# A change to a kernel

A Trainium2 kernel in Tile. Each change is traced through the code before it is run; then its result is given, and at the end why.

## The inputs

From the reference program:

~~~python
D_MODEL = 1024
BATCH = 1
SEQ = 256
DEPTH = 2
MIX_W = D_MODEL // 4
N_BRANCH = 4
CHUNK = 64
EPS = 1e-6
ROPE_BASE = 10000.0
CONV_K = 4
RET_HEADS = 4
RET_DK = MIX_W // RET_HEADS
RET_DV = MIX_W // RET_HEADS
SSD_HEADS = 4
SSD_P = MIX_W // SSD_HEADS
SSD_N = 128
SSD_GROUPS = 2
SSD_CONV_CH = MIX_W + 2 * SSD_GROUPS * SSD_N
GLA_HEADS = 4
GLA_DK = MIX_W // (2 * GLA_HEADS)
GLA_DV = MIX_W // GLA_HEADS
GLA_RANK = 16
GLA_TAU = 16.0
ML_HEADS = 4
ML_DK = MIX_W // ML_HEADS
ML_DV = MIX_W // ML_HEADS
D_FF = 2816
N_EXPERTS = 8
TOP_K = 2
EXPERT_FF = 2816
IN_SIZES = (
    MIX_W, MIX_W, MIX_W, MIX_W,
    MIX_W, SSD_CONV_CH, SSD_HEADS,
    GLA_HEADS * GLA_DK, GLA_HEADS * GLA_DK, MIX_W, MIX_W, GLA_RANK,
    2 * MIX_W, MIX_W, MIX_W, ML_HEADS, ML_HEADS,
    N_BRANCH * D_MODEL,
)
IN_COLS = sum(IN_SIZES)
kernel_name = 'hybrid_parallel_mixers_moe'
~~~

The reference program's inputs, by name, type and shape:

~~~text
x: float32 [1, 256, 1024]
mix_norm_g: float32 [2, 1024]
w_in: float32 [2, 1024, 7964]
ret_norm_g: float32 [2, 256]
ssd_conv_w: float32 [2, 4, 768]
ssd_conv_b: float32 [2, 768]
ssd_dt_bias: float32 [2, 4]
ssd_a_log: float32 [2, 4]
ssd_d: float32 [2, 4]
ssd_norm_g: float32 [2, 256]
gla_w_alpha: float32 [2, 16, 128]
gla_b_alpha: float32 [2, 128]
gla_norm_g: float32 [2, 256]
ml_conv_w: float32 [2, 4, 512]
ml_conv_b: float32 [2, 512]
ml_b_i: float32 [2, 4]
ml_b_f: float32 [2, 4]
ml_norm_g: float32 [2, 256]
w_branch: float32 [2, 4, 256, 1024]
w_out: float32 [2, 1024, 1024]
ffn_norm_g: float32 [2, 1024]
ffn_w1: float32 [1, 1024, 2816]
ffn_w3: float32 [1, 1024, 2816]
ffn_w2: float32 [1, 2816, 1024]
router_w: float32 [1, 1024, 8]
moe_w1: float32 [1, 8, 1024, 2816]
moe_w3: float32 [1, 8, 1024, 2816]
moe_w2: float32 [1, 8, 2816, 1024]
final_norm_g: float32 [1024]
~~~

## The kernel

This version passes the check below. Parts that the changes do not touch are left out, as marked.

~~~python
from collections import deque
from contextlib import ExitStack
import numpy as np
import concourse.bass as bass
import concourse.tile as tile
from concourse import mybir
from concourse._compat import with_exitstack
F32 = mybir.dt.float32
F32R = mybir.dt.float32r
I32 = mybir.dt.int32
BF16 = mybir.dt.bfloat16
U32 = mybir.dt.uint32
AF = mybir.ActivationFunctionType
OP = mybir.AluOpType
AX = mybir.AxisListType
PSUM = bass.MemoryType.PSUM
P = 128
D = 1024
S = 256
L = 2
KT = D // P
MW = 256
FF = 2816
NE = 8
EPS = 1e-6
BIG = 1e30
C_RQ, C_RK, C_RV, C_RG = 0, 256, 512, 768
# ... lines 28 to 38 stand in the diff
    f32 = np.float32
    half = 32
    inv = (10000.0 ** (-np.arange(half, dtype=np.float64) / half)).astype(f32)
    ang = np.arange(S, dtype=f32)[:, None] * inv[None, :]
    cos = np.cos(ang.astype(np.float64)).T
    sin = np.sin(ang.astype(np.float64)).T
    cols = {}
    cols["ident"] = np.eye(P)
# ... lines 47 to 56 left out
    cols["ones"] = np.ones((P, P))
    m = np.where(j > i, BIG, 0.0)
    cols["posmask"] = np.concatenate([m, np.zeros((P, P)), m], 1)
    cols["iota"] = np.tile(np.arange(P)[None, :], (P, 1))
# ... lines 61 to 73 left out
    order = ("ident", "iota", "tris", "ones", "tri", "hmask", "posmask", "gmask", "cos", "sin", "perm", "decay")
    offs, at = {}, 0
    for k in order:
        v = cols[k]
        offs[k] = (at, v.shape[1])
        at += v.shape[1]
# ... lines 80 to 82 left out
def _bcast(ap, dims):
    return bass.AP(tensor=ap.tensor, offset=ap.offset, ap=[[0, P]] + dims)
WARM = 10
ORDERED = {mybir.EngineType.DVE, mybir.EngineType.Activation}
class Load:
    def __init__(self, src, shape, use, axis=0, extra=None):
# ... lines 89 to 97 stand in the diff
    def step(self, now):
        try:
            n = next(self.gen)
            self.due = now + (1500 * n if n else 700)
        except StopIteration:
            self.done = True
class Trunk:
    def __init__(self, ctx, tc, a, out):
# ... lines 106 to 118 stand in the diff
        self.mixc = mixc
        self.mixk = mixc.tile([P, C_ARRAY.shape[1] - C_KEEP], F32, name="mixk")
        self.free, self.debt = deque("A"), 0
        self.n, self.now, self.active = 0, 0, []
    def num(self):
        self.n += 1
        return self.n
    def psum(self, shape=(P, 512)):
        return self.ps.tile(list(shape), F32, tag="ps", name=f"ps{self.num()}")
    def c(self, name):
        o, n = C_OFFS[name]
        return self.keep[:, o:o + n] if o < C_KEEP else self.mixk[:, o - C_KEEP:o - C_KEEP + n]
    def block(self, name, dt=F32):
        return self.wst.tile([P, 2048], dt, tag="blk", bufs=BLOCKS, name=f"{name}{self.num()}")
    def chunks(self, n, kind="A"):
        if n > 0:
            self.free.extend(kind * n)
        for _ in range(-n):
            if self.free:
                self.free.pop()
            else:
# ... lines 140 to 151 stand in the diff
                self.debt -= 1
            else:
                self.free.append(ld.kind)
        def prepare(n):
            fetch()
            while len(cut) < min(n, len(halves)):
                ld, i = halves[len(cut)]
                cut.append(self.cut(ld, i))
                if i == 1:
                    back(ld)
                fetch()
        at = 0
        self.prepare = lambda n: prepare(at + n)
        for e in plan:
            if isinstance(e, Side):
                self.spawn(e)
            elif isinstance(e, Load):
                for i in range(2):
                    prepare(at + AHEAD + 1)
                    e.use(i, *cut[at])
                    cut[at] = None
# ... lines 173 to 181 stand in the diff
            else:
                e()
        while self.active:
            self.tick(True)
    def spawn(self, sd):
        self.active.append(sd)
        sd.step(self.now)
    def tick(self, force=False):
        for sd in list(self.active):
            if not sd.done and (force or sd.due <= self.now):
                sd.step(self.now)
        self.active = [sd for sd in self.active if not sd.done]
    def finish(self, sd):
        for _ in range(1000):
            if sd.done:
                return
# ... lines 198 to 209 stand in the diff
        a, b = ld.shape
        if ld.axis == 0:
            a //= 2
            src = ld.raw[:, i * a:(i + 1) * a]
        else:
            b //= 2
            src = ld.raw[:, :, i * b:(i + 1) * b]
        more = 28 if ld.extra is not None else 0
        w = b + more
        parts = []
        for k in ("hi", "lo"):
            t = self.parts.tile([P, HALF], F32R, tag=k, bufs=SPL, name=f"{k}{self.num()}")
            parts.append(t[:, :a * w].rearrange("p (a b) -> p a b", a=a))
        hi, lo = parts
        nc = self.nc
        self.split(hi[:, :, :b], lo[:, :, :b], src)
        if more:
            self.split(hi[:, :, b:], lo[:, :, b:], self.narrow[ld.extra][:, i * a:(i + 1) * a])
        return hi, lo
    def split(self, hi, lo, src):
# ... lines 230 to 239 left out
    def tiles(self, outs, stats, movs, start, stop):
        for g, (a, b) in enumerate(zip(stats, movs)):
            gs = slice(SUB * g, SUB * g + SUB)
            ins = self.nc.tensor.matmul(outs[gs], a, b, start=start, stop=stop, tile_position=(0, SUB * g))
            self.tc.keep_in_program_order(ins)
        self.now += max(200, movs[0].free_size() * 1.676)
        self.tick()
    def warm(self, n):
        nc = self.nc
        pt = self.psum()
        for _ in range(n):
# ... lines 251 to 270 left out
    def load_gain(self, name, l, queue=None):
        src = self.a[name]
        if len(src.shape) == 2:
            src = src[l]
# ... lines 275 to 277 left out
    def load_tables(self):
# ... lines 279 to 282 left out
        rows = self.mixc.tile([102, P], F32, name="rows")
# ... lines 284 to 294 left out
        self.rows = rows
# ... lines 296 to 300 left out
    def load_narrow(self, l):
        raw = self.mixc.tile([P, KT, 28], F32, tag="narrow", bufs=1, name=f"narrow{l}")
# ... lines 303 to 311 left out
        pt = self.psum()
        nc.tensor.transpose(pt[:, :102], self.rows, self.c("ident")[:102, :102])
# ... lines 314 to 321 left out
        self.nc.scalar.activation(self.hg, self.hg, AF.Copy, scale=0.25)
    def rsqrt(self, out, ss, n):
        nc = self.nc
        sh = list(ss.shape)
# ... lines 326 to 340 left out
    def norm(self, gain, h=None):
        nc = self.nc
        n = self.num()
        if h is None:
            h = self.block("h").rearrange("p (a d) -> p a d", a=2)
        for t in range(2):
            s = self.act.tile([P, 1], F32, tag="s", bufs=2, name=f"s{t}_{n}")
            r = self.act.tile([P, 1], F32, tag="rstd", bufs=2, name=f"rstd{t}_{n}")
            nc.vector.tensor_add(s, self.ss[:, t, 0:1], self.ss[:, t, 1:2])
            self.rsqrt(r, s, D)
            for u in range(2):
                us = slice(u * 512, (u + 1) * 512)
                nc.vector.scalar_tensor_tensor(h[:, t, us], self.x[:, t, us], r, gain[:, us], op0=OP.mult, op1=OP.mult)
        return h
# ... lines 355 to 361 left out
                    self.nc.tensor.transpose(pt[:, k], h[:, t, (q + k) * P:(q + k + 1) * P], self.c("ident"))
# ... lines 363 to 368 left out
    def w_cols(self, w, c0, n, k0=0, k1=KT):
        return w.rearrange("(k p) c -> p k c", p=P)[:, k0:k1, c0:c0 + n]
    def proj_cm(self, w, c0, hT, done):
        st = {}
        def use(u, wh, wl):
            if u == 0:
                st["pt"] = self.psum((P, 2, S))
            hi, lo = hT()
            for k in range(KT):
                self.mm3(st["pt"][:, u], wh[:, k], wl[:, k], hi[:, k], lo[:, k], k == 0, k == KT - 1)
            if u == 1:
                done(st.pop("pt"))
        return [Load(self.w_cols(w, c0, 256), (KT, 256), use, axis=1)]
    def proj_tm(self, w, c0, hT, done):
        st = {}
        def use(k0, i, wh, wl):
            if k0 + i == 0:
                st["pt"] = [self.psum(), self.psum()]
            hi, lo = hT()
            for t in range(2):
                sl = slice(t * P, (t + 1) * P)
                for k in range(2):
                    kk = k0 + 2 * i + k
                    self.mm3(st["pt"][t], hi[:, kk, sl], lo[:, kk, sl], wh[:, k], wl[:, k], kk == 0, kk == KT - 1)
            if k0 + 2 * i == KT - 2:
                done(st.pop("pt"))
# ... lines 395 to 397 left out
        self.nc.tensor.transpose(out, col.to_broadcast([P, P]), self.c("ident"))
    def rows_of(self, col, hh):
        pt = self.psum()
# ... lines 401 to 403 left out
    def decays(self, rows, cols):
        nc = self.nc
        d = self.mo.tile([P, 384], F32, tag="dec", bufs=2, name=f"dec_{self.num()}")
        pm = self.c("posmask")
        nc.vector.scalar_tensor_tensor(d[:, :256], rows, cols[0], pm[:, :256], op0=OP.subtract, op1=OP.add)
        nc.vector.scalar_tensor_tensor(d[:, 256:], rows[:, P:], cols[1], pm[:, 256:], op0=OP.subtract, op1=OP.add)
        nc.scalar.activation(d, d, AF.Exp, scale=-1.0)
# ... lines 411 to 413 left out
        pt = self.psum()
# ... lines 415 to 424 left out
    def head_norm(self, y, o, gs, scale=None):
# ... lines 426 to 433 left out
        nc.vector.tensor_reduce(ss, sq, axis=AX.X, op=OP.add)
# ... lines 435 to 465 left out
    def mixers(self, l):
        nc, a, tc = self.nc, self.a, self.tc
        w = a["w_in"][l]
        ident = self.c("ident")
        G = {}
        plan = []
        add = plan.append
        T = lambda shape, name, bufs=1, dt=F32, tag=None: G["mp"].tile(
            list(shape), dt, tag=tag or name, bufs=bufs, name=f"{name}{l}")
        gs_tile = lambda name: T((P, 2, MW), name, 2, tag="gs")
# ... lines 476 to 490 left out
            G["mp"] = G["si"].enter_context(tc.tile_pool(name=f"mix{l}", bufs=1))
# ... lines 492 to 640 left out
            def go():
                yield 1
                G["gqk"] = gqk = T((P, 2, S), "gqk")
                nc.scalar.activation(gqk[:, 0], pt[:, 0], AF.Copy, scale=32.0 ** -0.5)
                nc.vector.tensor_copy(gqk[:, 1], pt[:, 1])
            add_side("gqk", go())
        def gla_scores():
            yield from wait("gqk")
# ... lines 649 to 664 left out
            yield from wait("gv")
# ... lines 666 to 738 left out
                    G["gs" + name] = gs = gs_tile("gs" + name)
# ... lines 740 to 759 left out
                def go():
                    if b0 == 0:
                        G["mqk"] = cm_tile("mqk", 4)
                    yield 1
                    yield from self.conv(pt, b0, 60 + l * 16, 92 + l * 4, 4, G["mqk"])
                add_side(f"mqk{b0}", go())
            return done
        def mlstm():
            for n in ("narrow", "mqk0", "mqk2"):
                yield from wait(n)
            cc, mcol, em, mqk = G["cc"], G["mcol"], G["em"], G["mqk"]
            yield from wait("mv")
# ... lines 772 to 775 left out
            for hh in range(4):
                rows = self.rows_of(mcol, hh)
                r0 = 64 * (hh % 2)
                sc = self.scores(mqk[r0:r0 + 64, 2 + hh // 2], mqk[r0:r0 + 64, hh // 2])
# ... lines 780 to 800 left out
        def ssd_conv(b0):
            def done(pt):
                def go():
                    if b0 == 0:
                        G["xbc"] = cm_tile("xbc", 6)
                    yield 1
                    yield from self.conv(pt, b0, l * 24, 48 + l * 6, 6, G["xbc"])
                add_side(f"xbc{b0}", go())
            return done
        def ssd():
            for n in ("narrow", "xbc0"):
                yield from wait(n)
# ... lines 813 to 823 left out
            for n in ("xbc2", "xbc4"):
                yield from wait(n)
            o, late = out_tile(), None
            for g in range(2):
                sc = self.scores(xbc[:, 2 + g], xbc[:, 4 + g])
                for hh in (2 * g, 2 * g + 1):
                    rows = self.rows_of(cum, hh)
# ... lines 831 to 857 left out
        def rotary(b):
            def done(pt):
                def go():
# ... lines 861 to 878 left out
        def retention():
            for n in ("rqk0", "rqk2"):
                yield from wait(n)
            rr, dec = G["rr"], self.c("decay")
            yield from wait("rv")
            o, late = out_tile(), None
            for hh in range(4):
                r0 = 64 * (hh % 2)
                sc = self.scores(rr[r0:r0 + 64, 2 + hh // 2], rr[r0:r0 + 64, hh // 2])
# ... lines 888 to 901 left out
        def need(*names):
            def go():
                for n in names:
                    self.finish(sides[n])
            add(go)
        gates = {}
        def gate(n, kb):
            def done(pt):
                def go():
                    yield 1
                    gates[n, kb] = g = self.mo.tile([P, 2, S], F32, tag="gate", bufs=GATES, name=f"gate{l}_{n}_{kb}")
                    nc.scalar.activation(g, pt, AF.Tanh, scale=0.5)
# ... lines 914 to 918 left out
        def branch(kb):
            def use(q, wh, wl):
# ... lines 921 to 924 left out
                yh, yl = G["yh"], G["yl"]
# ... lines 926 to 933 left out
                def go():
                    m = G["me"].tile([P, 4, S], F32, tag="m", bufs=2, name=f"m{l}_{kb}_{q}")
                    yield 1
                    for n2 in range(2):
                        for n in (2 * n2, 2 * n2 + 1):
                            nc.vector.scalar_tensor_tensor(m[:, n], gates[n, kb][:, q], 1.0, pts[n2][:, n % 2],
                                                           op0=OP.add, op1=OP.mult)
                    nc.gpsimd.tensor_tensor(m[:, 0:2], m[:, 0:2], m[:, 2:4], op=OP.add)
                    nc.gpsimd.tensor_tensor(m[:, 0], m[:, 0], m[:, 1], op=OP.add)
                    yield 1
                    self.split(G["mh"][:, kb + q], G["ml"][:, kb + q], m[:, 0])
# ... lines 945 to 972 left out
        for b in (0, 2):
            plan += self.proj_cm(w, C_MQK + b * P, hT, ml_conv(b))
# ... lines 975 to 977 left out
        plan += self.proj_tm(w, C_MV, hT, values("m", 3, "ml"))
        plan += self.proj_cm(w, C_GQ, hT, gla_qk)
        plan += self.proj_tm(w, C_GV, hT, values("g", 2, "silu"))
        need("ssd")
        for b in (0, 2):
            plan += self.proj_cm(w, C_RQ + b * P, hT, rotary(b))
        spawn("ret", retention)
        plan += self.proj_tm(w, C_RV, hT, values("r", 0, "silu"))
        plan += gate_loads(0)
        add(to_merge)
        add(branch(0))
# ... lines 989 to 996 stand in the diff
            add(lambda: self.chunks(-1))
        add(end)
        return plan
    def residual_loads(self, aT, w, before):
        wv = w.rearrange("(k p) d -> p k d", p=P)
        st = {}
        def use(c, k0, i, wh, wl):
            if c == 0:
                before(k0 + 2 * i)
            if k0 + i == 0:
                st[c] = [self.psum() for _ in range(2)]
            ah, al = aT()
            for t in range(2):
                sl = slice(t * P, (t + 1) * P)
                for k in range(2):
                    kk = k0 + 2 * i + k
                    self.mm3(st[c][t], ah[:, kk, sl], al[:, kk, sl], wh[:, k], wl[:, k], kk == 0, kk == KT - 1)
            if k0 + 2 * i == KT - 2:
                def go():
                    if c == 0:
                        yield 1
                    for t in range(2):
                        self.add_x(t, c, st[c][t])
# ... lines 1020 to 1022 left out
    def ffn(self, l):
        nc, a, tc = self.nc, self.a, self.tc
        w1, w3, w2 = a["ffn_w1"][l // 2], a["ffn_w3"][l // 2], a["ffn_w2"][l // 2]
        w2v = w2.rearrange("(f p) d -> p f d", p=P)
        NF = FF // 256
        G, plan, gch = {}, [], {}
        hT = lambda: G["hT"]
        def begin():
            G["so"] = ExitStack()
            G["fp"] = G["so"].enter_context(tc.tile_pool(name=f"ffn{l}", bufs=2))
# ... lines 1033 to 1036 left out
        def up(f):
            got = []
            def done(pt):
# ... lines 1040 to 1042 left out
                def go():
                    yield 1
                    tiles = [G["fp"].tile([P, 2, S], dt, tag=n, name=f"{n}{l}_{f}")
                             for n, dt in (("g", F32), ("gh", F32R), ("gl", F32R))]
                    g, gh, gl = tiles
                    nc.scalar.activation(g, got[0], AF.Silu)
                    nc.vector.tensor_mul(g, g, got[1])
                    yield 0
                    self.split(gh, gl, g)
                    G[f] = gh, gl
# ... lines 1053 to 1055 left out
        def down(f):
            def use(u, wh, wl):
                self.finish(gch[f])
                if f == 0 and u == 0:
                    G["acc"] = [[self.psum() for _ in range(2)] for _ in range(2)]
                gh, gl = G[f]
                for t in range(2):
                    sl = slice(t * P, (t + 1) * P)
                    for c in range(2):
                        cs = slice(c * 512, (c + 1) * 512)
                        self.mm3(G["acc"][t][c], gh[:, u, sl], gl[:, u, sl], wh[:, 0, cs], wl[:, 0, cs],
                                 f == 0 and u == 0, f == NF - 1 and u == 1)
            return Load(w2v[:, 2 * f:2 * f + 2], (2, D), use)
# ... lines 1069 to 1073 left out
        plan.append(begin)
        for f in range(NF):
            plan += up(f)
            if f:
                plan.append(down(f - 1))
        plan.append(down(NF - 1))
        plan.append(end)
        return plan
    def route(self, l):
        nc, a = self.nc, self.a
        ident = self.c("ident")
# ... lines 1085 to 1091 stand in the diff
        self.turned(h, lambda q, t, pt: nc.scalar.activation(hT[:, q, t], pt, AF.Copy))
        self.rows_in_parts(h)
        nc.scalar.dma_start(self.kept.rearrange("p (a d) -> p a d", a=2), h)
        pl = self.psum()
        lg = T((P, 2, NE), "lg")
        for t in range(2):
            for k in range(KT):
                nc.tensor.matmul(pl[:, t * NE:(t + 1) * NE], hT[:, k, t * P:(t + 1) * P], self.rw[:, k],
                                 start=k == 0, stop=k == KT - 1)
        nc.vector.tensor_copy(lg, pl[:, :2 * NE].rearrange("p (t e) -> p t e", t=2))
        self.warm(6)
        iota = self.c("iota")
        io = iota[:, None, :NE].to_broadcast([P, 2, NE])
        io8 = T((P, 2, NE), "io8")
        nc.vector.tensor_scalar(io8, io, -float(NE), None, op0=OP.add)
        tb = lambda ap: ap[:, :, None].to_broadcast([P, 2, NE])
        tops, ohs = [], []
        cur = lg
        for r in range(2):
            m, i_ = T((P, 2), f"m{r}"), T((P, 2), f"i{r}")
            c, oh = T((P, 2, NE), f"c{r}"), T((P, 2, NE), f"oh{r}")
            nc.vector.tensor_reduce(m, cur, axis=AX.X, op=OP.max)
            nc.vector.tensor_tensor(c, cur, tb(m), op=OP.is_equal)
            nc.vector.tensor_mul(c, c, io8)
            nc.vector.tensor_reduce(i_, c, axis=AX.X, op=OP.min)
            nc.vector.tensor_tensor(oh, io8, tb(i_), op=OP.is_equal)
            if r == 0:
                cur = T((P, 2, NE), "lg2")
                nc.vector.scalar_tensor_tensor(cur, oh, -3e38, lg, op0=OP.mult, op1=OP.add)
            tops.append(m)
            ohs.append(oh)
        sel_ = T((P, 2, NE), "sel", F32R)
        sel = sel_.bitcast(F32)
        nc.vector.tensor_add(sel_, ohs[0], ohs[1])
        pk = self.psum()
        tris, ones = self.ranks[:, :P], self.ranks[:, P:]
        pv = [pk[:, i * NE:(i + 1) * NE] for i in range(3)]
        nc.tensor.matmul(pv[0], tris, sel_[:, 0], start=True, stop=True)
        nc.tensor.matmul(pv[1], ones, sel_[:, 0], start=True, stop=False)
        nc.tensor.matmul(pv[1], tris, sel_[:, 1], start=False, stop=True)
        self.slot = slot = T((P, 2, NE), "slot")
# ... lines 1133 to 1145 stand in the diff
            nc.scalar.activation(e2, e2, AF.Exp)
            pool.tensor_scalar(gw[:, 0], e2, 1.0, None, op0=OP.add)
            nc.vector.reciprocal(gw[:, 0], gw[:, 0])
            pool.tensor_tensor(gw[:, 1], gw[:, 0], e2, op=OP.mult)
            self.gate = gate = T((P, 2, NE), "gate")
            for r in range(2):
                pool.tensor_tensor(ohs[r], ohs[r], tb(gw[:, r]), op=OP.mult)
# ... lines 1153 to 1305 stand in the diff
                    nc.vector.tensor_add(xs, pt, xs)
                    if last:
                        self.squares(t, c)
        def go(name, s, gen):
            st[name, s] = sd = Side(gen)
            self.spawn(sd)
# ... lines 1312 to 1351 stand in the diff
                us = slice(u * 512, (u + 1) * 512)
                queue.dma_start(ov[:, t, us], y[:, t, us])
@with_exitstack
def trunk(ctx, tc, a, out):
    t = Trunk(ctx, tc, a, out)
    plan = [t.load_x, "fetch", lambda: t.load_narrow(0), lambda: t.chunks(2), "fetch", t.load_tables]
    for l in range(L):
        plan += t.mixers(l)
        if l == 0:
            plan.append(lambda: t.load_narrow(1))
        if l % 2 == 0:
            plan += t.ffn(l)
        else:
            plan += t.moe(l)
    t.run(plan)
    t.moe_rest(L - 1)
# ... lines 1368 to 1387 left out
~~~

## The check

Each version is built for the chip and then run in the instruction-level simulator with its race detector on. The run must end, and the outputs must be finite and agree with the reference within bounds. A version can fail by a data race, a semaphore race, a deadlock, NaN or inf, wrong values, a read of memory that it has not written, or a refusal by the build. The simulator fills memory that was never written with NaN and refuses most reads of bytes that still belong to an earlier tile. Tile gives a tile its slot at its first write; tiles of one tag take their slots in the order in which the code first writes them, while other ready work may be reordered; a deadlock over slots is found when the kernel is built.

## Change 1, to the kernel above

~~~diff
--- before.py
+++ after.py
@@ -28,11 +28,16 @@
 C_SZ, C_XBC, C_DT = 1024, 1280, 2048
 C_GQ, C_GK, C_GV, C_GR, C_GA = 2052, 2180, 2308, 2564, 2820
 C_MQK, C_MV, C_MO, C_MI, C_MF, C_GATE = 2836, 3348, 3604, 3860, 3864, 3868
-SPL, AHEAD, GATES, BLOCKS, MORE = 4, 2, 5, 10, 1
+SPL, AHEAD, GATES, BLOCKS = 4, 2, 5, 10
 HALF = 4 * 284
-SUB, CAP, TEAM = 32, 96, 4
+SUB, CAP, TEAM, FULL = 32, 64, 4, 2
 SLOTS = CAP * TEAM
 ROUNDS = SLOTS // P
+WIDE = SLOTS + FULL * SUB
+TEAMS = NE // TEAM
+PASSES = S // CAP
+WEIGHTS = 5
+GS = 5
 COLS = ((0, 1024), (1024, 1024), (2048, 768))
 LEVELS = (128, 64, 32, 16, 8, 4, 2, 1)
 def _constants():
@@ -89,9 +94,8 @@
         self.src, self.shape, self.use, self.axis, self.extra = src, shape, use, axis, extra
         self.raw = None
 class Step:
-    def __init__(self, srcs, shape, use):
-        self.use = use
-        self.parts = [Load(src, shape, None) for src in srcs]
+    def __init__(self, src, n, use):
+        self.src, self.n, self.use = src, n, use
 class Side:
     def __init__(self, gen):
         self.gen, self.due, self.done = gen, 0, False
@@ -106,13 +110,13 @@
         self.ctx, self.tc, self.nc, self.a, self.out = ctx, tc, tc.nc, a, out
         pool = lambda name, **kw: ctx.enter_context(tc.tile_pool(name=name, **kw))
         self.const = pool("const", bufs=1)
-        self.wst = pool("wst", bufs=1)
         self.ps = pool("ps", bufs=8, space=PSUM)
         self.act = pool("act", bufs=1)
         self.x = self.const.tile([P, 2, D], F32, name="x")
         self.ss = self.const.tile([P, 2, 2], F32, name="ss")
         self.keep = self.const.tile([P, C_KEEP], F32, name="keep")
         self.cutting = ExitStack()
+        self.wst = self.cutting.enter_context(tc.tile_pool(name="wst", bufs=1))
         self.parts = self.cutting.enter_context(tc.tile_pool(name="parts", bufs=1))
         self.mixed = ExitStack()
         mixc = self.mixed.enter_context(tc.tile_pool(name="mixc", bufs=1))
@@ -140,12 +144,15 @@
                 self.debt += 1
     def run(self, plan):
         cuts = [e for e in plan if isinstance(e, Load)]
-        loads = [ld for e in plan for ld in ([e] if isinstance(e, Load) else e.parts if isinstance(e, Step) else [])]
+        loads = [e for e in plan if isinstance(e, (Load, Step))]
         halves = [(ld, i) for ld in cuts for i in range(2)]
         cut, fetched = [], [0]
         def fetch():
             while fetched[0] < len(loads) and self.free:
-                self.fetch(loads[fetched[0]], self.free.popleft())
+                ld = loads[fetched[0]]
+                if isinstance(ld, Step) != (self.free[0] == "W"):
+                    break
+                self.fetch(ld, self.free.popleft())
                 fetched[0] += 1
         def back(ld):
             if self.debt:
@@ -173,9 +180,8 @@
                     at += 1
             elif isinstance(e, Step):
                 fetch()
-                e.use([ld.raw for ld in e.parts])
-                for ld in e.parts:
-                    back(ld)
+                e.use(e.raw)
+                back(e)
                 fetch()
             elif e == "fetch":
                 fetch()
@@ -198,12 +204,14 @@
             self.tick(True)
         raise RuntimeError("a chain does not end")
     def fetch(self, ld, kind):
+        ld.kind = kind
+        if kind == "W":
+            raw = self.quads.tile([P, TEAM, 1024], F32, tag="quad", bufs=WEIGHTS, name=f"quad{self.num()}")
+            ld.raw = raw[:, :, :ld.n]
+            self.nc.sync.dma_start(ld.raw, ld.src)
+            return
         a, b = ld.shape
-        ld.kind = kind
-        if kind == "A":
-            raw = self.block("raw")
-        else:
-            raw = self.more.tile([P, 2048], F32, tag="raw", bufs=MORE, name=f"raw{self.num()}")
+        raw = self.block("raw")
         ld.raw = raw[:, :a * b].rearrange("p (a b) -> p a b", a=a)
         self.nc.sync.dma_start(ld.raw, ld.src)
     def cut(self, ld, i):
@@ -989,8 +997,6 @@
         for kb in range(2, KT, 2):
             plan += gate_loads(kb)
             add(branch(kb))
-        if l == L - 1:
-            add(lambda: self.chunks(4))
         plan += self.residual_loads(lambda: (G["mh"], G["ml"]), a["w_out"][l], lambda k: need_now(
             f"merge{k}_0", f"merge{k}_1"))
         if l < L - 1:
@@ -1085,7 +1091,7 @@
         mp = self.mp
         T = lambda shape, name, dt=F32: mp.tile(list(shape), dt, tag=name, name=name)
         self.warm(WARM)
-        early = lambda n: mp.tile([P, 8, SLOTS], F32, tag="gT", bufs=3, name=n).rearrange("p a b -> p (a b)")[:, :2048]
+        early = lambda n: mp.tile([P, 8, WIDE], F32, tag="gT", bufs=3, name=n).rearrange("p a b -> p (a b)")[:, :2048]
         h = self.norm(self.gains["ffn_norm_g", l], early("h_moe").rearrange("p (a d) -> p a d", a=2))
         self.load_gain("final_norm_g", 0)
         hT = early("hT_moe").rearrange("p (k s) -> p k s", k=KT)
@@ -1133,13 +1139,44 @@
         nc.vector.scalar_tensor_tensor(slot, pk[:, :2 * NE].rearrange("p (t e) -> p t e", t=2), 1.0, sel,
                                        op0=OP.add, op1=OP.mult)
         nc.vector.tensor_scalar(slot, slot, -1.0, None, op0=OP.add)
+        def share(n, count):
+            sh = {}
+            TT = lambda shape, name, dt=F32: mp.tile(list(shape), dt, tag=f"{name}_{n}", name=f"{name}_{n}")
+            v = nc.vector
+            big, pre = TT((P, NE), "big"), TT((P, NE), "pre")
+            v.tensor_scalar(big, count, float(CAP), None, op0=OP.is_gt)
+            b4, p4 = [t_.rearrange("p (s e) -> p s e", s=TEAMS) for t_ in (big, pre)]
+            nc.gpsimd.memset(p4[:, :, 0:1], 0.0)
+            v.tensor_copy(p4[:, :, 1:2], b4[:, :, 0:1])
+            for i in range(2, TEAM):
+                v.tensor_add(p4[:, :, i:i + 1], p4[:, :, i - 1:i], b4[:, :, i - 1:i])
+            sh["of"] = of = TT((P, FULL, NE), "of")
+            for j in range(FULL):
+                v.scalar_tensor_tensor(of[:, j], pre, float(j), big, op0=OP.is_equal, op1=OP.mult)
+            def rest():
+                who, wi = TT((P, FULL, TEAMS, TEAM), "who"), TT((P, FULL * TEAMS), "wi")
+                for j in range(FULL):
+                    v.tensor_tensor(who[:, j], of[:, j].rearrange("p (s e) -> p s e", s=TEAMS),
+                                    iota[:, None, :TEAM].to_broadcast([P, TEAMS, TEAM]), op=OP.mult)
+                v.tensor_reduce(wi, who.rearrange("p j s e -> p (j s) e"), axis=AX.X, op=OP.add)
+                sh["who"] = TT((P, FULL * TEAMS), "whoi", I32)
+                v.tensor_copy(sh["who"], wi)
+                sh["done"], sh["left"] = TT((P, NE), "done"), TT((P, NE), "left")
+                v.tensor_add(sh["done"], of[:, 0], of[:, 1])
+                v.tensor_scalar(sh["done"], sh["done"], float(SUB), float(CAP), op0=OP.mult, op1=OP.add)
+                v.tensor_tensor(sh["left"], count, sh["done"], op=OP.subtract)
+                most = TT((P, 1), "most")
+                v.tensor_reduce(most, sh["left"], axis=AX.X, op=OP.max)
+                v.tensor_scalar(most, most, 0.0, None, op0=OP.max)
+                sh["most"] = TT((P, 1), "mosti", I32)
+                v.tensor_copy(sh["most"], most)
+            sh["rest"] = rest
+            return sh
+        self.share = share
         def later():
             nc.tensor.matmul(pv[2], ones, sel_[:, 0], start=True, stop=False)
             nc.tensor.matmul(pv[2], ones, sel_[:, 1], start=False, stop=True)
-            cmax = T((P, 1), "cmax")
-            nc.vector.tensor_reduce(cmax, pv[2], axis=AX.X, op=OP.max)
-            self.ci = T((P, 1), "ci", I32)
-            nc.vector.tensor_copy(self.ci, cmax)
+            self.shares = [share(0, pv[2])]
             e2, gw = T((P, 2), "e2"), T((P, 2, 2), "gw")
             pool = nc.gpsimd
             pool.tensor_tensor(e2, tops[1], tops[0], op=OP.subtract)
@@ -1153,153 +1190,218 @@
             pool.tensor_tensor(gate, ohs[0], ohs[1], op=OP.add)
         self.later = later
     def rows_in_parts(self, h):
-        self.hh, self.hl = [[self.mp.tile([P, D], F32R, tag="g", bufs=2 * ROUNDS, name=f"{n}{self.num()}")
+        self.hh, self.hl = [[self.mp.tile([P, D], F32R, tag="g", bufs=GS, name=f"{n}{self.num()}")
                              for _ in range(2)] for n in ("hh", "hl")]
         for t in range(2):
             self.nc.scalar.activation(self.hh[t], h[:, t], AF.Copy)
             (self.nc.vector, self.nc.gpsimd)[t].tensor_tensor(self.hl[t], h[:, t], self.hh[t].bitcast(F32),
                                                               op=OP.subtract)
-    def experts(self, l, first):
+    def experts(self, l, n, first):
         nc, a = self.nc, self.a
         e0 = l // 2
         ident, iota = self.c("ident"), self.c("iota")
-        w1, w3, w2 = a["moe_w1"][e0], a["moe_w3"][e0], a["moe_w2"][e0]
-        w2v = [w2[e].rearrange("(f p) d -> p f d", p=P) for e in range(NE)]
+        w1, w3 = [a[w][e0].rearrange("e (k p) c -> k p e c", p=P) for w in ("moe_w1", "moe_w3")]
+        w2 = a["moe_w2"][e0].rearrange("e (f p) d -> f p e d", p=P)
         T = lambda shape, name, bufs=1, dt=F32: self.mp.tile(list(shape), dt, tag=name, bufs=bufs,
                                                              name=f"{name}{self.num()}")
         whose = lambda r: [(TEAM * r + g) * SUB // CAP for g in range(TEAM)]
+        half_of, full_of = [0, 0, 1, 1], [0, 1, 0, 1]
         st = {}
+        def extra():
+            of = self.shares[n]["of"]
+            z = T((P, 2, NE), "z")
+            nc.vector.tensor_scalar(z, self.slot, 1.0 - CAP, None, op0=OP.add)
+            for name, src in (("zo", z), ("go", self.gate)):
+                mix = T((P, 2, FULL, NE), "mix", 2)
+                for t in range(2):
+                    nc.vector.tensor_tensor(mix[:, t], src[:, t, None, :].to_broadcast([P, FULL, NE]), of, op=OP.mult)
+                st[name] = out = T((P, 2, FULL, TEAMS), name)
+                nc.vector.tensor_reduce(out.rearrange("p t j s -> p (t j s)"),
+                                        mix.rearrange("p t j (s e) -> p (t j s) e", s=TEAMS), axis=AX.X, op=OP.add)
+        def hot(s):
+            e = s * TEAM
+            pm = st["pm", s] = T((P, 2, SLOTS + P), "pm", 2, F32R)
+            for t in range(2):
+                nc.vector.tensor_tensor(pm[:, t, :SLOTS].rearrange("p (e s) -> p e s", e=TEAM),
+                                        self.slot[:, t, e:e + TEAM, None].to_broadcast([P, TEAM, CAP]),
+                                        iota[:, None, :CAP].to_broadcast([P, TEAM, CAP]), op=OP.is_equal)
+        def hot_extra(s):
+            pm = st["pm", s]
+            for t in range(2):
+                for c in range(2):
+                    o = SLOTS + c * FULL * SUB
+                    nc.vector.tensor_tensor(pm[:, t, o:o + FULL * SUB].rearrange("p (j i) -> p j i", j=FULL),
+                                            st["zo"][:, t, :, s, None].to_broadcast([P, FULL, SUB]),
+                                            iota[:, None, 1:1 + SUB].to_broadcast([P, FULL, SUB]), op=OP.is_equal)
         def gather(s):
-            slot, e = self.slot, s * TEAM
-            pm = st["pm", s] = T((P, 2, TEAM, CAP), "pm", 2, F32R)
-            for t in range(2):
-                nc.vector.tensor_tensor(pm[:, t], slot[:, t, e:e + TEAM, None].to_broadcast([P, TEAM, CAP]),
-                                        iota[:, None, :CAP].to_broadcast([P, TEAM, CAP]), op=OP.is_equal)
-            flat = [pm[:, t].rearrange("p e s -> p (e s)") for t in range(2)]
-            X = st["X", s] = T((P, KT, SLOTS), "X", 2)
+            pm = st["pm", s]
+            X = st["X", s] = T((P, KT, WIDE), "X", 2)
+            rows = [(self.hh[0], 0), (self.hh[1], 1), (self.hl[0], 0), (self.hl[1], 1)]
             yield 1
             for k in range(KT):
                 pt = self.psum((P, SLOTS))
                 ks = slice(k * P, (k + 1) * P)
-                for i, (src, t) in enumerate(((self.hh, 0), (self.hh, 1), (self.hl, 0), (self.hl, 1))):
-                    nc.tensor.matmul(pt, src[t][:, ks], flat[t], start=i == 0, stop=i == 3)
-                yield 1
+                for i, (src, t) in enumerate(rows):
+                    nc.tensor.matmul(pt, src[:, ks], pm[:, t, :SLOTS], start=i == 0, stop=i == 3)
+                yield 0
                 if k % 2:
-                    nc.vector.tensor_copy(X[:, k], pt)
+                    nc.vector.tensor_copy(X[:, k, :SLOTS], pt)
                 else:
-                    nc.scalar.activation(X[:, k], pt, AF.Copy)
+                    nc.scalar.activation(X[:, k, :SLOTS], pt, AF.Copy)
+        def gather_extra(s):
+            pm, X = st["pm", s], st["X", s]
+            rows = [(self.hh[0], 0), (self.hh[1], 1), (self.hl[0], 0), (self.hl[1], 1)]
+            pt = self.psum((P, KT, FULL * SUB))
+            for k in range(KT):
+                ks = slice(k * P, (k + 1) * P)
+                for i, (src, t) in enumerate(rows):
+                    nc.tensor.matmul(pt[:, k], src[:, ks], pm[:, t, SLOTS:WIDE], start=i == 0, stop=i == 3)
+                yield 0
+            nc.vector.tensor_copy(X[:, :, SLOTS:], pt)
+        def both(s):
+            yield from gather(s)
+            yield from gather_extra(s)
         def spread(s):
             pm, e = st["pm", s], s * TEAM
-            flat = [pm[:, t].rearrange("p e s -> p (e s)") for t in range(2)]
-            pg = T((P, 2, TEAM, CAP), "pg")
-            for t in range(2):
-                nc.vector.tensor_tensor(pg[:, t], pm[:, t].bitcast(F32),
+            pg = T((P, 1024), "g", GS)[:, :2 * (SLOTS + P)].rearrange("p (t s) -> p t s", t=2)
+            for t in range(2):
+                nc.vector.tensor_tensor(pg[:, t, :SLOTS].rearrange("p (e s) -> p e s", e=TEAM),
+                                        pm[:, t, :SLOTS].bitcast(F32).rearrange("p (e s) -> p e s", e=TEAM),
                                         self.gate[:, t, e:e + TEAM, None].to_broadcast([P, TEAM, CAP]), op=OP.mult)
+                for c in range(2):
+                    o = SLOTS + c * FULL * SUB
+                    view = lambda x: x[:, t, o:o + FULL * SUB].rearrange("p (j i) -> p j i", j=FULL)
+                    nc.vector.tensor_tensor(view(pg), view(pm.bitcast(F32)),
+                                            st["go"][:, t, :, s, None].to_broadcast([P, FULL, SUB]), op=OP.mult)
             yield 2
-            pT = st["pT", s] = T((P, ROUNDS, 2, P), "pT", 2, F32R)
-            gs = st["gs", s] = T((P, ROUNDS), "gs", 2)
-            ps = self.psum((P, ROUNDS))
-            pgf = [pg[:, t].rearrange("p e s -> p (e s)") for t in range(2)]
-            for r in range(ROUNDS):
+            pT = st["pT", s] = T((P, ROUNDS + 2, 2, P), "pT", 2, F32R)
+            nc.gpsimd.memset(pT[:, ROUNDS:].bitcast(F32), 0.0)
+            gs = st["gs", s] = T((P, ROUNDS + 1), "gs", 2)
+            ps = self.psum((P, ROUNDS + 1))
+            for r in range(ROUNDS + 1):
                 rs = slice(r * P, (r + 1) * P)
                 for t in range(2):
-                    nc.tensor.matmul(ps[:, r:r + 1], pgf[t][:, rs], self.c("ones")[:, :1], start=t == 0, stop=t == 1)
+                    nc.tensor.matmul(ps[:, r:r + 1], pg[:, t, rs], self.c("ones")[:, :1], start=t == 0, stop=t == 1)
             yield 1
             nc.vector.tensor_copy(gs, ps)
-            for r in range(ROUNDS):
+            for r in range(ROUNDS + 1):
                 rs = slice(r * P, (r + 1) * P)
                 pt = self.psum((P, 2, P))
                 for t in range(2):
-                    nc.tensor.transpose(pt[:, t], flat[t][:, rs].bitcast(F32), ident)
+                    nc.tensor.transpose(pt[:, t], pm[:, t, rs].bitcast(F32), ident)
                 yield 1
-                nc.vector.tensor_copy(pT[:, r], pt)
+                if r < ROUNDS:
+                    nc.vector.tensor_copy(pT[:, r], pt)
+                else:
+                    for c in range(2):
+                        cs = slice(c * FULL * SUB, (c + 1) * FULL * SUB)
+                        nc.vector.tensor_copy(pT[cs, ROUNDS + c], pt[cs])
+        def pick(s, raw, n_):
+            if ("who", s) not in st:
+                who = self.shares[n]["who"]
+                why = "an index of a team"
+                for j, eng in enumerate((mybir.EngineType.DVE, mybir.EngineType.Activation)):
+                    for s_ in range(TEAMS):
+                        i = j * TEAMS + s_
+                        st["who", s_] = st.get(("who", s_), []) + [nc.values_load(
+                            who[0:1, i:i + 1], engines=(eng,), min_val=0, max_val=TEAM - 1,
+                            skip_runtime_bounds_check_because=why)]
+            own = T((P, FULL, 1024), "own", 2)
+            v0, v1 = st["who", s]
+            nc.vector.tensor_copy(own[:, 0:1, :n_], raw[:, bass.ds(v0, 1)])
+            nc.scalar.activation(own[:, 1:2, :n_], raw[:, bass.ds(v1, 1)], AF.Copy)
+            return own[:, :, :n_]
+        def round_(outs, stat, raw, own, w, begins, ends):
+            for h in range(2):
+                hs = slice(h * w, (h + 1) * w)
+                for r in range(ROUNDS):
+                    self.tiles(outs[h, r], [stat[:, i:i + SUB] for i in range(P * r, P * r + P, SUB)],
+                               [raw[:, e, hs] for e in whose(r)], begins, ends)
+            self.tiles(outs["full"], [stat[:, SLOTS + SUB * j:SLOTS + SUB * j + SUB] for j in full_of],
+                       [own[:, j, c * w:(c + 1) * w] for c, j in zip(half_of, full_of)], begins, ends)
         def up(s, ci):
-            c0, n = COLS[ci]
+            c0, n_ = COLS[ci]
+            w_2 = n_ // 2
             got = {}
-            def use(w_, j, raws):
-                if w_ + j + ci == 0:
-                    self.finish(st["gather", s])
-                X = st["X", s]
-                if j == 0:
-                    for h in range(2):
-                        for r in range(ROUNDS):
-                            got[w_, h, r] = self.psum()[:, :n // 2]
-                for u in range(2):
-                    k = 2 * j + u
-                    for h in range(2):
-                        hs = slice(h * n // 2, (h + 1) * n // 2)
-                        for r in range(ROUNDS):
-                            at = [P * r + SUB * g for g in range(TEAM)]
-                            self.tiles(got[w_, h, r], [X[:, k, i:i + SUB] for i in at],
-                                       [raws[e][:, u, hs] for e in whose(r)], k == 0, k == KT - 1)
-                if j == KT // 2 - 1:
+            def use(w_, k, raw):
+                if k == 0:
+                    if w_ + ci == 0:
+                        self.finish(st["gather", s])
+                    got[w_] = {key: self.psum()[:, :w_2] for key in
+                               [(h, r) for h in range(2) for r in range(ROUNDS)] + ["full"]}
+                round_(got[w_], st["X", s][:, k], raw, pick(s, raw, n_), w_2, k == 0, k == KT - 1)
+                if k == KT - 1:
+                    if s + ci + w_ == 0:
+                        self.finish(st["gather", 1])
+                        go("spread", 1, spread(1))
                     st["act", s, ci, w_] = sd = Side((silu, act)[w_](s, ci, got))
                     self.spawn(sd)
-            return [Step([self.w_cols(w[s * TEAM + e], c0, n, 2 * j, 2 * j + 2) for e in range(TEAM)], (2, n),
-                         lambda raws, w_=w_, j=j: use(w_, j, raws))
-                    for w_, w in enumerate((w1, w3)) for j in range(KT // 2)]
+            return [Step(w[k, :, s * TEAM:(s + 1) * TEAM, c0:c0 + n_], n_, lambda raw, w_=w_, k=k: use(w_, k, raw))
+                    for w_, w in enumerate((w1, w3)) for k in range(KT)]
+        def halves(s, ci):
+            w = COLS[ci][1] // 2
+            g = st["g", s, ci]
+            return [((h, r), g[r][:, h * w:(h + 1) * w]) for h in range(2) for r in range(ROUNDS)] + [
+                ("full", g[ROUNDS][:, :w])]
         def silu(s, ci, got):
-            c0, n = COLS[ci]
-            g = st["g", s, ci] = [T((P, 1024), "g", 2 * ROUNDS) for _ in range(ROUNDS)]
-            for h in range(2):
-                for r in range(ROUNDS):
-                    nc.scalar.activation(g[r][:, h * n // 2:(h + 1) * n // 2], got[0, h, r], AF.Silu)
+            st["g", s, ci] = [T((P, 1024), "g", GS) for _ in range(ROUNDS)] + [T((P, 512), "g2", 2)]
+            for key, gv in halves(s, ci):
+                nc.scalar.activation(gv, got[0][key], AF.Silu)
             yield 0
         def act(s, ci, got):
-            c0, n = COLS[ci]
-            g = st["g", s, ci]
-            gT = st["gT", s, ci] = T((P, 8, SLOTS), "gT", 3)
-            for h in range(2):
-                for r in range(ROUNDS):
-                    gv = g[r][:, h * n // 2:(h + 1) * n // 2]
-                    nc.vector.tensor_mul(gv, gv, got[1, h, r])
-            nb = n // 2 // P
-            for h in range(2):
-                for r in range(ROUNDS):
-                    yield 1
-                    pt = self.psum((P, 4, P))
-                    for b in range(nb):
-                        nc.tensor.transpose(pt[:, b], g[r][:, (h * nb + b) * P:(h * nb + b + 1) * P], ident)
+            w = COLS[ci][1] // 2
+            nb = w // P
+            gT = st["gT", s, ci] = T((P, 8, WIDE), "gT", 3)
+            for key, gv in halves(s, ci):
+                nc.vector.tensor_mul(gv, gv, got[1][key])
+            for key, gv in halves(s, ci):
+                yield 1
+                pt = self.psum((P, 4, P))
+                for b in range(nb):
+                    nc.tensor.transpose(pt[:, b], gv[:, b * P:(b + 1) * P], ident)
+                if key == "full":
+                    for c in range(2):
+                        cs = slice(c * FULL * SUB, (c + 1) * FULL * SUB)
+                        nc.scalar.activation(gT[:, c * nb:(c + 1) * nb, SLOTS:], pt[:, :nb, cs], AF.Copy)
+                else:
+                    h, r = key
                     nc.scalar.activation(gT[:, h * nb:(h + 1) * nb, r * P:(r + 1) * P], pt[:, :nb], AF.Copy)
         def down(s):
-            def use(j, raws):
-                if j == 0:
-                    st["y", s] = [[self.psum() for _ in range(2)] for _ in range(ROUNDS)]
-                y = st["y", s]
-                for u in range(2):
-                    fb = 2 * j + u
-                    ci = min(fb // 8, 2)
-                    if fb % 8 == 0:
-                        self.finish(st["act", s, ci, 1])
-                    gT = st["gT", s, ci][:, fb - 8 * ci]
-                    for c in range(2):
-                        cs = slice(c * 512, (c + 1) * 512)
-                        for r in range(ROUNDS):
-                            at = [P * r + SUB * g for g in range(TEAM)]
-                            self.tiles(y[r][c], [gT[:, i:i + SUB] for i in at], [raws[e][:, u, cs] for e in whose(r)],
-                                       fb == 0, fb == FF // P - 1)
-                if j == FF // P // 2 - 1:
+            def use(fb, raw):
+                if fb == 0:
+                    st["y", s] = {key: self.psum() for key in
+                                  [(c, r) for c in range(2) for r in range(ROUNDS)] + ["full"]}
+                ci = min(fb // 8, 2)
+                if fb % 8 == 0:
+                    self.finish(st["act", s, ci, 1])
+                last = fb == FF // P - 1
+                round_(st["y", s], st["gT", s, ci][:, fb - 8 * ci], raw, pick(s, raw, D), D // 2, fb == 0, last)
+                if last:
                     self.spawn(Side(scatter(s)))
-            return [Step([w2v[s * TEAM + e][:, 2 * j:2 * j + 2] for e in range(TEAM)], (2, D),
-                         lambda raws, j=j: use(j, raws)) for j in range(FF // P // 2)]
+            return [Step(w2[fb, :, s * TEAM:(s + 1) * TEAM], D, lambda raw, fb=fb: use(fb, raw))
+                    for fb in range(FF // P)]
         def scatter(s):
             y, pT, gs = st.pop(("y", s)), st["pT", s], st["gs", s]
-            last = s == NE // TEAM - 1
+            last = s == TEAMS - 1
             parts = {}
-            for c in range(2):
-                for r in range(ROUNDS):
-                    part = T((P, 1024), "g", 2 * ROUNDS, F32R)
-                    yh, yl = parts[c, r] = part[:, :512], part[:, 512:]
-                    sc = gs[:, r:r + 1]
-                    nc.scalar.activation(yh, y[r][c], AF.Copy, scale=sc)
-                    nc.vector.scalar_tensor_tensor(yl, y[r][c], sc, yh.bitcast(F32), op0=OP.mult, op1=OP.subtract)
+            for key in list(y):
+                if key == "full":
+                    r, (yh, yl) = ROUNDS, [T((P, 512), "g2", 2, F32R) for _ in range(2)]
+                else:
+                    part = T((P, 1024), "g", GS, F32R)
+                    r, yh, yl = key[1], part[:, :512], part[:, 512:]
+                parts[key] = yh, yl
+                sc = gs[:, r:r + 1]
+                nc.scalar.activation(yh, y[key], AF.Copy, scale=sc)
+                nc.vector.scalar_tensor_tensor(yl, y[key], sc, yh.bitcast(F32), op0=OP.mult, op1=OP.subtract)
             yield 0 if last else 4
             for c in range(2):
                 for t in range(2):
                     pt = self.psum()
-                    for r in range(ROUNDS):
-                        for i, part in enumerate(parts[c, r]):
-                            nc.tensor.matmul(pt, pT[:, r, t], part, start=r + i == 0, stop=r + i == ROUNDS)
+                    terms = [(pT[:, r, t], p_) for r in range(ROUNDS) for p_ in parts[c, r]]
+                    terms += [(pT[:, ROUNDS + c, t], p_) for p_ in parts["full"]]
+                    for i, (to, part) in enumerate(terms):
+                        nc.tensor.matmul(pt, to, part, start=i == 0, stop=i == len(terms) - 1)
                     if not last:
                         yield 1
                     xs = self.x[:, t, c * 512:(c + 1) * 512]
@@ -1312,40 +1414,47 @@
         plan = []
         if first:
             plan += first
-        plan.append(lambda: (go("gather", 0, gather(0)), self.finish(st["gather", 0])))
+        plan.append(lambda: (hot(0), go("gather", 0, both(0))))
         if first:
             plan.append(lambda: self.later())
-        for s in range(NE // TEAM):
-            if s == 0:
-                plan.append(lambda: (go("gather", 1, gather(1)), go("spread", 0, spread(0)), go("spread", 1, spread(1))))
+        plan.append(lambda: (extra(), hot_extra(0), first and self.shares[0]["rest"](), self.finish(st["gather", 0])))
+        plan.append(lambda: (hot(1), hot_extra(1), go("gather", 1, both(1)), go("spread", 0, spread(0))))
+        for s in range(TEAMS):
             for ci in range(len(COLS)):
                 plan += up(s, ci)
             plan.append(lambda s=s: self.finish(st["spread", s]))
+            if s == 0 and n == 0:
+                plan.append(self.shares_left)
             plan += down(s)
         return plan
     def moe(self, l):
         def begin():
             self.mixed.close()
             self.cutting.close()
+            self.quads = self.ctx.enter_context(self.tc.tile_pool(name="quads", bufs=1))
             self.mp = self.ctx.enter_context(self.tc.tile_pool(name="moe", bufs=1))
-            self.more = self.ctx.enter_context(self.tc.tile_pool(name="more", bufs=1))
-            self.chunks(2)
-            self.chunks(MORE, "B")
-        return self.experts(l, [begin, "fetch", lambda: self.route(l)])
+            self.free, self.debt = deque("W" * WEIGHTS), 0
+        return self.experts(l, 0, [begin, "fetch", lambda: self.route(l)])
+    def shares_left(self):
+        for n in range(1, PASSES):
+            self.shares.append(self.share(n, self.shares[-1]["left"]))
+            self.shares[-1]["rest"]()
     def moe_rest(self, l):
-        most = self.nc.values_load(self.ci[0:1, 0:1], min_val=0, max_val=S)
-        for n in range(CAP, S, CAP):
-            with self.tc.If(most > n):
-                self.nc.vector.tensor_scalar(self.slot, self.slot, -float(CAP), None, op0=OP.add)
-                again = self.mp.tile([P, 8, SLOTS], F32, tag="gT", bufs=3, name=f"again{n}")
+        for n in range(1, PASSES):
+            most = self.nc.values_load(self.shares[n - 1]["most"][0:1, 0:1], min_val=0, max_val=S)
+            with self.tc.If(most > 0):
+                self.nc.vector.tensor_tensor(self.slot, self.slot, self.shares[n - 1]["done"][:, None, :].to_broadcast(
+                    [P, 2, NE]), op=OP.subtract)
+                again = self.mp.tile([P, 8, WIDE], F32, tag="gT", bufs=3, name=f"again{n}")
                 again = again.rearrange("p a b -> p (a b)")[:, :2048]
                 self.nc.sync.dma_start(again, self.kept)
                 self.rows_in_parts(again.rearrange("p (a d) -> p a d", a=2))
-                self.run(self.experts(l, None))
+                self.run(self.experts(l, n, None))
     def final(self):
         nc = self.nc
         g = self.gains["final_norm_g", 0]
-        y = self.norm(g)
+        y = self.mp.tile([P, 8, WIDE], F32, tag="gT", bufs=3, name="out_rows").rearrange("p a b -> p (a b)")[:, :2048]
+        y = self.norm(g, y.rearrange("p (a d) -> p a d", a=2))
         ov = self.out.rearrange("o (t p) d -> p (o t) d", p=P)
         for t in range(2):
             for u, queue in enumerate((nc.sync, nc.scalar)):
~~~

### Trace

1. The hunks, in order.
- Constants: `CAP` 64, `FULL` 2, so `SLOTS` 256, `ROUNDS` 2, `WIDE` 320, `TEAMS` 2, `PASSES` 4.
- `Step` now holds one source. `fetch` uses tag `quad` (5 × 16 KiB) and kind "W", and pool `wst` moves into `cutting`.
- The `chunks(4)` call goes. `early` uses `WIDE`.
- `share` makes `big`, `pre`, `of`, `who`, `done`, `left`, `most`. `later` calls it on `pv[2]`.
- `experts` gains extra columns in `pm`, `X`, `pT`, `gs`, `gT`, a fifth PSUM bank "full", `own` copies at register offsets, and tag `g2`. `g` has 5 slots.
- `moe_rest` loops over shares. `final` writes into a `gT` tile.

2. Fetching. Could a Step take an "A" block or a Load take a "W"? `if isinstance(ld, Step) != (self.free[0] == "W"): break` stops both. `begin` sets `self.free, self.debt = deque("W" * WEIGHTS), 0`. Every Load precedes it in the plan, so each has already been cut. The later `run` calls start with the five W's that `back` returned.

3. Closed pools. `self.mixed.close()` precedes `self.cutting.close()`, the reverse of opening, and inside `cutting` `parts` was opened after `wst`. `block` must not run afterwards. `route` passes `early(...)` to `norm`, `final` passes `out_rows`, and `again` is a `gT` tile. The bodies of `squares` and `warm` are left out.

4. Space, per partition. Before: `wst` 81920, `more` 8192, `gT` 36864, `g` 24576, `X` 24576, `pm` 6144, `pg` 3072, `pT` 6144, in all 191488. After: `quad` 81920, `gT` 3×10240 = 30720, `g` 20480, `g2` 4096, `X` 20480, `pm` 2×3072 = 6144, `pT` 2×4096 = 8192, `own` 16384, in all 188416. That is 3072 less. New small tags: four shares of about 384 bytes make 1536, and `mix` 256, `z` 64, `zo` and `go` 64 make about 1920 in total. The sum stays below the passing one.

5. The share. With counts 70, 50, 90, 80, `big` = 1,0,1,1 and `pre` = 0,1,1,2. Then `of[0]` picks expert 0, `of[1]` expert 2, and expert 3 keeps 64. `done` = 96,64,96,64 and `left` = -26,-14,-6,16. The first pass covers 64 or 96 and the three others cover at least 64 each, so 256 tokens are reached. `p4[:, :, 0:1]` is memset and columns 1 to 3 are written before `of` reads them. Only one operand of `left` is in PSUM, `pv[2]`, as the Trainium skill's PSUM page demands of VectorE.

6. The extra slots. `z` is slot - 63, so slots 64..95 give 1..32, matched by `iota[:, None, 1:1 + SUB]`. An unselected token has slot -1, so z = -64. Where no expert is full, `zo` is 0 and matches nothing. After a pass `slot` has `done` subtracted and served tokens become negative. No token is counted twice.

7. Is `pm` read before `hot_extra` fills it? `go("gather", 0, both(0))` runs only to `yield 1`. `later`, `extra` and `hot_extra(0)` contain no `tiles` call, hence no `tick`. `finish` comes last in that lambda. For team 1 both `hot` calls precede `go`. The extra area runs 256..383, two copies of 64, and fills the width 384.

8. `gather_extra`: `(P, KT, 64)` is 512 fp32, one bank. Each k closes its four-matmul group before the next start. By the same PSUM page a start clears only bits, and finished columns are not accumulated onto again. The single copy follows all eight.

9. The rounds. `whose(0)` = 0,0,1,1 and `whose(1)` = 2,2,3,3, matching 64 slots per expert. "full" takes stationary columns 256+32j for j = 0,1,0,1 and moving halves 0,0,1,1, so partitions 0..63 hold half 0 and 64..127 half 1. For columns 2048..2815, `w_2` is 384 and `nb` 3. In `act`, `pt[:, :nb, cs]` is the 64 rows of half c and goes to blocks c·nb onward at `SLOTS:`, 64 wide.

10. The scatter. `pT[:, ROUNDS + c]` is zeroed, then rows `cs` are written. The other half's rows of `full` are therefore multiplied by zero, and they are finite since all four column groups of the bank are written. `gs[:, ROUNDS]` sums `pg` columns 256..383, the same row order. The memset goes through `.bitcast(F32)` on an F32R tile that a matmul later reads. Whether the builder objects to that producer is not stated in the Trainium skill; zero has the same value in both forms.

11. `pick`. `who` has index j·TEAMS+s, and `i = j * TEAMS + s_` matches. v0 is loaded for VectorE, which runs `tensor_copy`, and v1 for ScalarE, which runs `activation`. Both values are 0..3, since `of[j]` is one-hot within a team or zero. `rest()` writes `whoi` before the first Step of pass 0, and `shares_left` writes the others before the If blocks. `st` is new per pass, so each If loads its own registers.

12. PSUM slots in written order. During `up(0,0)`, w1 holds 5 banks, gather 1 one, spread 0 one: 7 of 8. At its end gather 1 is finished and `silu` emits all five reads at spawn. w3 then takes 5 beside at most two spread tiles. `act` emits its five multiplications before its first yield, and its transposes are read without a yield between. `down` holds 5, and `scatter` reads them all before yielding. Is a writer placed ahead of the reads that free its bank? None is found.

13. Tag `g`. The rows take 4 slots and `pg` of team 0 the fifth. `pg` of team 1 comes only after `self.finish(st["gather", 1])`, so the row slots have all their readers written. `silu` then adds 2. `scatter(0)` takes 4 parts; `silu(1, 0)` needs 2 more, making 6 against 5. That silu follows eight k steps of five `tiles` calls at about 858, some 34000 on `now`. The scatter's waits are 6000 plus three of 1500, so its matmuls are written first. `g2` behaves alike: two parts, released before `silu(1, 0)`.

14. Other tags. `gT` has 3: two early tiles, then one per ci, and gT(1,0) waits for fb 7 of `down(0)`, already written. `own` has 2, and the slot of trip k is freed by the matmuls of trip k-2, written earlier. `quad` has 5, one returned per Step after its readers.

15. Correction to step 5: the later shares may get negative counts. `big` is then 0 for such a count, and where no expert's `left` is above 0, `most` is clamped at 0 and `self.tc.If(most > 0)` skips the pass. Since `left` never grows, skipped passes leave `slot` needing no update.

16. Weighing. No certain fault is met. The riskiest new access is the register-indexed `raw[:, bass.ds(v0, 1)]`, closed by `sh["who"]` being written in `rest()` before the first `pick`. What remains open is the F32 memset of `pT` and the unseen `squares`. Should it fail, a build refusal would be likeliest, then a slot deadlock. The forecast is a pass.

Verdict before the run: it passes the check (chance of passing: 72 in 100).

### Result

The version passed the check. It also gave the right result on a Trainium2 chip.

## Why change 1 passed

A near version deadlocked:

~~~text
DeadlockException: Deadlock detected!
Tile left_1_12258 (needed by I-12218, BassTileConditionalBlock from kernel.py::1445) is waiting for a slot of tag 'left_1' (without tag= or offset=, a tile's tag is its name) of pool 'moe' (bufs=1); all of that tag's slots are held by left_1_9551.
If the tiles on a line above must be live at the same time, raise bufs= for their tag or give some of them another tag.
  line 1493, in kernel: with tile.TileContext(nc) as tc:
~~~

From that version to this one:

~~~diff
--- before.py
+++ after.py
@@ -1418,5 +1418,5 @@
         if first:
             plan.append(lambda: self.later())
-        plan.append(lambda: (extra(), hot_extra(0), self.shares[n]["rest"](), self.finish(st["gather", 0])))
+        plan.append(lambda: (extra(), hot_extra(0), first and self.shares[0]["rest"](), self.finish(st["gather", 0])))
         plan.append(lambda: (hot(1), hot_extra(1), go("gather", 1, both(1)), go("spread", 0, spread(0))))
         for s in range(TEAMS):
~~~

The near version broke at the share tiles. `share(n, count)` gives each a tag such as `left_1` in pool `moe`, where bufs=1, and `rest()` creates `left` anew on every call. `shares_left` already calls `rest()` once for shares 1 to 3, and share 2 is built with `count` bound to share 1's `left`.

In the near version every pass ran `self.shares[n]["rest"]()`. Pass 1, inside its `If`, would then write a second `left_1`. The first is still wanted: share 2's `rest`, called again in pass 2, evaluates `v.tensor_tensor(sh["left"], count, sh["done"], ...)` with `count` the old tile. The new tile comes first in program order, and the old one's last reader comes after it.

The message says just this: `left_1_12258`, needed by a `BassTileConditionalBlock`, waits for the slot held by `left_1_9551`. It does not name the late reader; in the printed code the only read of the first `left_1` that comes after the second is `count` in share 2's `rest`.

`first and self.shares[0]["rest"]()` keeps this version right: `first` is `None` in the later passes, so each share tag gets only one tile. The deciding rule, one slot per tag when bufs=1, is in the message.

The trace in hindsight. The forecast was right, but its tag count was incomplete. Steps 12 to 14 walk PSUM, `g`, `g2`, `gT`, `own` and `quad`, and a recount agrees with the trace's numbers: 191488 against 188416 bytes in step 4, 6 tiles against 5 slots of `g` in step 13. The share tags with bufs=1, where the near version deadlocked, are never tested for a second write. Step 11 comes nearest: it places `rest()` before the first Step of pass 0 and `shares_left` before the `If` blocks, without saying that the guard stops a repeat.

The pass settles the memset doubt of step 10 for the builder, and the chip run also gave right results. Steps 3 and 16 rested on unseen bodies, `squares` among them.

To carry over. When a helper that creates tiles in bufs=1 tags is called from several places, count its calls per tag and check whether a closure built from the first tile still reads it after the second call's write.
